# A change to a kernel

A Trainium2 kernel in raw Bass. Each change is traced through the code before it is run; then its result is given, and at the end why.

## The inputs

From the reference program:

~~~python
D_MODEL = 2048
BATCH = 1
SEQ = 256
DEPTH = 1
HEAD_DIM = 128
A_HEADS = 12
DILATED_PATTERNS = ((128, 1), (512, 4), (2048, 16))
B_HEADS = 8
M_HEADS = 4
M_HEAD_DIM = 256
MEM_LEN = 256
A_WIDTH = A_HEADS * HEAD_DIM
B_WIDTH = B_HEADS * HEAD_DIM
M_WIDTH = M_HEADS * M_HEAD_DIM
N_BRANCH = 3
BLK = 128
REL_BUCKETS = 32
REL_MAX_DIST = 2048
EPS = 1e-6
IN_WIDTHS = (A_WIDTH, A_WIDTH, A_WIDTH, A_WIDTH,
             B_WIDTH, B_WIDTH, B_WIDTH, B_WIDTH, B_HEADS,
             M_WIDTH, M_WIDTH, N_BRANCH * D_MODEL)
IN_COLS = 4 * A_WIDTH + 4 * B_WIDTH + B_HEADS + 2 * M_WIDTH + N_BRANCH * D_MODEL
kernel_name = "hybrid_gated_dilated_fox_memory_block"
_drawn_inputs = setup_inputs
def setup_inputs(seed: int = 0) -> dict:
    key = jax.random.key(seed)
    ks = jax.random.split(key, 20)
    f32 = jnp.float32
    def gain(k, shape):
        return 1.0 + 0.02 * jax.random.normal(k, shape, f32)
    return {
        "x": jax.random.normal(ks[0], (BATCH, SEQ, D_MODEL), f32),
        "mem": jax.random.normal(ks[1], (BATCH, MEM_LEN, D_MODEL), f32),
        "norm_g": gain(ks[2], (DEPTH, D_MODEL)),
        "mem_norm_g": gain(ks[3], (DEPTH, D_MODEL)),
        "w_in": jax.random.normal(ks[4], (DEPTH, D_MODEL, IN_COLS), f32) * D_MODEL ** -0.5,
        "b_forget": jnp.linspace(2.0, 6.0, B_HEADS, dtype=f32)[None]
                    + 0.1 * jax.random.normal(ks[5], (DEPTH, B_HEADS), f32),
        "b_gate": 0.02 * jax.random.normal(ks[6], (DEPTH, N_BRANCH, D_MODEL), f32),
        "rel_bias": 0.1 * jax.random.normal(ks[7], (REL_BUCKETS, A_HEADS), f32),
        "q_norm_a": gain(ks[8], (DEPTH, HEAD_DIM)),
        "k_norm_a": gain(ks[9], (DEPTH, HEAD_DIM)),
        "q_norm_b": gain(ks[10], (DEPTH, HEAD_DIM)),
        "k_norm_b": gain(ks[11], (DEPTH, HEAD_DIM)),
        "q_norm_m": gain(ks[12], (DEPTH, M_HEAD_DIM)),
        "k_norm_m": gain(ks[13], (DEPTH, M_HEAD_DIM)),
        "w_mem_kv": jax.random.normal(ks[14], (DEPTH, D_MODEL, 2 * M_WIDTH), f32) * D_MODEL ** -0.5,
        "w_proj_a": jax.random.normal(ks[15], (DEPTH, A_WIDTH, D_MODEL), f32) * A_WIDTH ** -0.5,
        "w_proj_b": jax.random.normal(ks[16], (DEPTH, B_WIDTH, D_MODEL), f32) * B_WIDTH ** -0.5,
        "w_proj_m": jax.random.normal(ks[17], (DEPTH, M_WIDTH, D_MODEL), f32) * M_WIDTH ** -0.5,
        "w_out": jax.random.normal(ks[18], (DEPTH, D_MODEL, D_MODEL), f32) * D_MODEL ** -0.5,
    }
def setup_inputs(seed=0):
    import zlib
    import numpy as np
    out = dict(_drawn_inputs(seed))
    spreads = {}
    factors = {'norm_g': 8.0,
     'mem_norm_g': 8.0,
     'b_gate': 8.0,
     'rel_bias': 8.0,
     'q_norm_a': 8.0,
     'k_norm_a': 8.0,
     'q_norm_b': 8.0,
     'k_norm_b': 8.0,
     'q_norm_m': 8.0,
     'k_norm_m': 8.0}
    for name, (base, spread) in spreads.items():
        noise = np.random.default_rng([zlib.crc32(name.encode()), seed]).standard_normal(out[name].shape)
        drawn = base * np.exp(spread * noise) if base else spread * noise
        out[name] = __import__('jax').numpy.asarray(drawn.astype(out[name].dtype))
    for name, factor in factors.items():
        out[name] = (out[name] * factor).astype(out[name].dtype)
    return out
~~~

## The kernel

This version passes the check below. Parts that the changes do not touch are left out, as marked.

~~~python
import math
import numpy as np
import concourse.bass as bass
from concourse import mybir
from concourse.alu_op_type import AluOpType as ALU
F32 = mybir.dt.float32
F32R = mybir.dt.float32r
ACT = mybir.ActivationFunctionType
AX = mybir.AxisListType
P = 128
D = 2048
S = 256
TT = S // P
KT = D // P
CW = 512
A_HEADS, B_HEADS, M_HEADS, HD, MD = 12, 8, 4, 128, 256
AW, BW, MW = A_HEADS * HD, B_HEADS * HD, M_HEADS * MD
A0 = 0
B0 = 4 * AW
F0 = B0 + 4 * BW
M0 = F0 + B_HEADS
G0 = M0 + 2 * MW
NCOLS = G0 + 3 * D
EPS = 1e-6
MASKED = 1e30
LK = 4
UK = 2
RING = 4
CU = KT // UK
BODY_U = 4 * CU
PROJ_K = (MW // P, AW // P, BW // P)
MERGE_U = 3 * CU + sum(PROJ_K) // UK
M_GROUPS = MW // CW
A_GROUPS = AW // CW
B_GROUPS = BW // CW
AB_GROUPS = A_GROUPS + B_GROUPS
GROUPS = M_GROUPS + AB_GROUPS
NCH = D // CW
OZ_M, OZ_A, OZ_B = 0, PROJ_K[0], PROJ_K[0] + PROJ_K[1]
SEG = 3 * P
S_SCORES = (0, 1)
S_PROBT = (9, 10)
S_PV = 14
S_QT, S_KT = 15, 23
S_OZT = 20
U_Z = (2, 3)
U_LOGITS = (3, 5)
U_PROBS = (4, 6)
U_COPY = (12, 13)
U_OZ = (17, 18)
U_SQ = (10, 18)
U_NORM = (13, 21)
U_EVAC = (18, 26)
U_SPLIT = (23, 24)
U_V = (27, 28)
def last_use(slot, n):
    return max(x for x in range(n) if x % RING == slot)
def x_evac(s):
    return {0: (0,), 1: (1, 2), 2: (3, 4), 3: (5, 6), 4: (7,)}.get(s, ())
def hybrid_block(nc, x, mem, norm_g, mem_norm_g, w_in, b_forget, b_gate, rel_bias,
                 q_norm_a, k_norm_a, q_norm_b, k_norm_b, q_norm_m, k_norm_m,
                 w_mem_kv, w_proj_a, w_proj_b, w_proj_m, w_out, consts, onehot, out):
    def sb(name, shape, dt=F32):
        return nc.alloc_sbuf_tensor(name, shape, dt)
# ... lines 65 to 70 left out
    group = sb("group", [P, 8 * 1024])
    def part(at, n):
        return group[:, at:at + n]
    qT = part(0, 1024).rearrange("p (b s) -> p b s", b=4)
    kT = part(1024, 1024).rearrange("p (b s) -> p b s", b=4)
    v_sb = part(2048, 1024).rearrange("p (t c) -> p t c", t=TT)
    silz = part(3072, 1024).rearrange("p (t c) -> p t c", t=TT)
    qn = part(4096, 1024).rearrange("p (t c) -> p t c", t=TT)
    probs = part(5120, 4 * SEG).rearrange("p (h c) -> p h c", h=4)
    probs_m = part(5120, 1024).rearrange("p (h t c) -> p h t c", h=2, t=TT)
    bias = part(5120 + 4 * SEG, 4 * SEG).rearrange("p (h c) -> p h c", h=4)
    mem_sb = part(0, 2 * D).rearrange("p (t c) -> p t c", t=TT)
    waste = part(3 * D, D)
    fbT = part(5120, S)[0:B_HEADS]
    gates = [part(1024 * i, 1024).rearrange("p (t c) -> p t c", t=TT) for i in range(3)]
    merged, product = silz, qn
    gate_b = part(5120 + 4 * SEG, 3 * CW).rearrange("p (i c) -> p i c", i=3)
    res = [part(0, 1024), part(1024, 1024), part(5120, 1024), part(5120 + 4 * SEG, 1024)]
    res = [r.rearrange("p (t c) -> p t c", t=TT) for r in res]
    cst = sb("cst", [P, P + S + S])
    ident = cst[:, 0:P]
    tri = cst[:, P:P + S]
    causal = cst[:, P + S:P + 2 * S]
    oh = sb("oh", [33, SEG])
    rel = sb("rel", [33, A_HEADS])
    dvec = oh[0:A_HEADS, :]
    gains = sb("gains", [P, 8])
    gq = sb("gq", [P, AB_GROUPS + 2])
    gk = sb("gk", [P, AB_GROUPS + 2])
    gcur = sb("gcur", [P, 2])
    wf = sb("wf", [P, KT, B_HEADS])
    wf_hi, wf_lo = (o[:, 0, 0:KT * B_HEADS].rearrange("p (k h) -> p k h", k=KT) for o in ozT)
    bf = sb("bf", [P, B_HEADS])
    ls = [sb(f"ls{i}", [P, TT, B_HEADS]) for i in range(8)]
    ccol = sb("ccol", [P, TT, B_HEADS])
    half = sb("half", [P, 8])
    gx = sb("gx", [P, KT])
    gm = sb("gm", [P, KT])
    ssx = sb("ssx", [P, 4])
    msx = sb("msx", [P, 4])
    rsx = sb("rsx", [P, 4])
    hrx = sb("hrx", [P, TT])
    ss = sb("ss", [P, 8])
    ms = sb("ms", [P, 8])
    rs = sb("rs", [P, 8])
    rmin = sb("rmin", [P, 8])
    den = sb("den", [P, 8])
    inv = sb("inv", [P, 8])
    spare = sb("spare", [P, 2])
    rden = sb("rden", [P, 8])
    rel_dram = nc.dram_tensor("rel_by_distance", (A_HEADS, SEG), F32, kind="Internal").ap()
    bias_dram = nc.dram_tensor("bias_tiles", (AB_GROUPS, P, 4, SEG), F32, kind="Internal").ap()
    acc = [[nc.alloc_psum_tensor(f"acc{c}{t}", [P, CW], F32) for t in range(TT)] for c in range(2)]
    side = [nc.alloc_psum_tensor(f"side{i}", [P, CW], F32) for i in range(4)]
    x_banks = side + acc[1] + side[0:2]
    sem = nc.alloc_semaphore
    load_in = [sem(f"load_in{i}") for i in range(RING)]
    x_in = [sem(f"x_in{i}") for i in range(TT)]
    gx_in, mem_in = sem("gx_in"), sem("mem_in")
    ident_in, cst_in = sem("ident_in"), sem("cst_in")
    small_in, wf_in = sem("small_in"), sem("wf_in")
    hi_done, lo_done, unit_used = sem("hi_done"), sem("lo_done"), sem("unit_used")
    chunk_taken = sem("chunk_taken")
    scores_done, logits_done, probs_done = sem("scores_done"), sem("logits_done"), sem("probs_done")
    probT_done, probT_copied, pv_done = sem("probT_done"), sem("probT_copied"), sem("pv_done")
    inv_done, rden_done, oz_done = sem("inv_done"), sem("rden_done"), sem("oz_done")
    ozT_done, oz_hi, oz_lo = sem("ozT_done"), sem("oz_hi"), sem("oz_lo")
    squares, sums, means, roots = sem("squares"), sem("sums"), sem("means"), sem("roots")
    qkT_done, qkT_evac = sem("qkT_done"), sem("qkT_evac")
    z_tanh, gains_set = sem("z_tanh"), sem("gains_set")
    bias_in, bias_out = sem("bias_in"), sem("bias_out")
    gb_in, gate_tanh = sem("gb_in"), sem("gate_tanh")
    mixed, mergedT_done, m_hi, m_lo = sem("mixed"), sem("mergedT_done"), sem("m_hi"), sem("m_lo")
    res_in, out_sem = sem("res_in"), sem("out_sem")
    pre = {n: sem("pre_" + n) for n in (
        "half rel gains sumx meanx rootx halfx xT x_hi x_lo wf_hi wf_lo dvec dvec_sb dvec_out "
        "summ meanm rootm mTp mT_hi mT_lo "
        "fbT fbT_sb fb v0 v1 vneg e u ln c1 c2 c3 c4 lf wtri ccol ccol_sb crow fbias").split()}
    def at(n, k):
        return n + k
    x_v = x.rearrange("b (t p) d -> (b t) p d", p=P)
    mem_v = mem.rearrange("b (t p) d -> (b t) p d", p=P)
    out_v = out.rearrange("b (t p) d -> (b p) t d", p=P)
    x_c = x.rearrange("b (t p) d -> (b p) t d", p=P)
    w_in_v = w_in.rearrange("l (p k) n -> (l p) k n", k=KT)
    w_kv_v = w_mem_kv.rearrange("l (p k) n -> (l p) k n", k=KT)
    w_pa = w_proj_a.rearrange("l (k p) n -> (l p) k n", p=P)
    w_pb = w_proj_b.rearrange("l (k p) n -> (l p) k n", p=P)
    w_pm = w_proj_m.rearrange("l (k p) n -> (l p) k n", p=P)
    w_o = w_out.rearrange("l (k p) n -> (l p) k n", p=P)
    def body_chunks(kind, b):
        if kind == "m":
            return [(w_in_v[:, :, M0:], b * CW), (w_kv_v, b * CW), (w_kv_v[:, :, MW:], b * CW),
                    (w_in_v[:, :, M0 + MW:], b * CW)]
        if kind == "a":
            return [(w_in_v[:, :, A0 + i * AW:], b * CW) for i in range(4)]
        return [(w_in_v[:, :, B0 + i * BW - A_GROUPS * CW:], b * CW) for i in range(4)]
    block = nc.Block()
    with block as block:
        @block.sync
        def _(sp):
# ... lines 172 to 174 left out
            def load(view, col, k, slot):
                sp.dma_start(raw[:, slot], view[:, k:k + LK, bass.ds(col, CW)]).then_inc(load_in[slot], 16)
            def loads(chunks, u0, before):
                i = 0
                for view, col, tiles in chunks:
                    for k in range(0, tiles, LK):
# ... lines 181 to 191 left out
                        if before is None and i == 3:
                            sp.dma_start(cst[:, P:], consts[:, P:]).then_inc(cst_in, 16)
                        i += 1
            def body(kind, b, u0, before):
                loads([(w, c, KT) for w, c in body_chunks(kind, b)], u0, before)
# ... lines 197 to 204 left out
            def merge(n, first, u0, before):
                c = (n - first) * CW
                views = [(w_in_v[:, :, G0 + i * D:], KT) for i in (2, 0, 1)]
                views += [(w_pm, PROJ_K[0]), (w_pa, PROJ_K[1]), (w_pb, PROJ_K[2])]
                loads([(w[:, :, first * CW:], c, tiles) for w, tiles in views], u0, before)
# ... lines 210 to 233 left out
        def _(act):
            def hi(u0, s, lc, before=BODY_U):
                ld = s // 2
                slot = ld % RING
                act.wait_ge(load_in[slot], at(16 * lc[slot], 16 * (ld // RING + 1)))
                if s >= RING:
                    act.wait_ge(unit_used, at(u0, s - RING + 1))
                elif not (isinstance(u0, int) and u0 == 0):
                    act.wait_ge(unit_used, at(u0, last_use(s, before) - before + 1))
                act.activation(whi[:, s % RING], raw[:, slot, UK * (s % 2):UK * (s % 2) + UK], ACT.Copy)\
                   .then_inc(hi_done, 1)
# ... lines 245 to 253 left out
            act.dma_start(oh[:], onehot).then_inc(small_in, 16)
            act.dma_start(bf[:], b_forget.to_broadcast([P, B_HEADS])).then_inc(small_in, 16)
            act.wait_ge(gx_in, 32)
            act.activation(spare[:, 0:1], gx[:, 0:1], ACT.Tanh)
            def tokens_hi(j):
                act.wait_ge(pre["xT"], j + 1)
                for i in range(2):
                    k = 2 * j + i
                    o = act.activation(hT[0][:, k], x_banks[j][:, i * S:(i + 1) * S], ACT.Copy, scale=gx[:, k:k + 1])
                o.then_inc(pre["x_hi"], 1)
            def beside_first(s):
                if s in (12, 13):
                    t = s - 12
                    if t:
                        act.wait_ge(pre["summ"], t)
                    act.activation(waste, mem_sb[:, t], ACT.Square, accum_out=ssx[:, 2 + t:3 + t])\
                       .then_inc(pre["summ"], 1)
                if s == 1:
                    with nc.allow_non_contiguous_dma(reason="eight columns, once"):
                        act.dma_start(wf[:], w_in_v[:, :, F0:F0 + B_HEADS]).then_inc(wf_in, 16)
                for r in range(2):
                    for j in range(4):
                        if s == 7 + 3 * r + j // 2:
                            act.wait_ge(pre["mTp"], 4 * r + j + 1)
                            for i in range(2):
                                k = 8 * r + 2 * j + i
                                o = act.activation(mT[0][:, k], side[j][:, i * S:(i + 1) * S], ACT.Copy,
                                                   scale=gm[:, k:k + 1])
                            o.then_inc(pre["mT_hi"], 1)
                if s == 9:
                    act.wait_ge(wf_in, 16)
                    act.activation(wf_hi, wf[:], ACT.Copy).then_inc(pre["wf_hi"], 1)
                if s == 17:
                    act.wait_ge(pre["vneg"], 1)
                    act.activation(ls[3][:], ls[2][:], ACT.Exp).then_inc(pre["e"], 1)
                if s == 15:
                    act.wait_ge(pre["dvec"], 1)
                    act.activation(dvec, side[2][0:A_HEADS, 0:SEG], ACT.Copy).then_inc(pre["dvec_sb"], 1)
                    act.wait_ge(pre["dvec_sb"], 1)
                    act.dma_start(rel_dram, dvec).then_inc(pre["dvec_out"], 16)
                if s == 19:
                    act.wait_ge(pre["u"], 1)
                    act.activation(ls[5][:], ls[4][:], ACT.Ln).then_inc(pre["ln"], 1)
                if s == 18:
                    act.wait_ge(pre["dvec_out"], 16)
                    for g in range(A_GROUPS):
                        for c0, n, d0 in ((0, 2 * P, 0), (P, P, 2 * P)):
                            src = bass.AP(rel_dram.tensor, g * 4 * SEG + P - 1 + c0, [[SEG, 4], [-1, P], [1, n]])
                            act.dma_start(bias_dram[g, :, :, d0:d0 + n].rearrange("p h c -> h p c"), src)\
                               .then_inc(bias_out, 16)
                if s in (27, 31):
                    i = (27, 31).index(s)
                    act.wait_ge(pre["fbias"], i + 1)
                    act.dma_start(bias_dram[A_GROUPS + i], bias).then_inc(bias_out, 16)
            def square(kind, w, c, norm, t):
                act.wait_ge(unit_used, CU * c + CU)
                if isinstance(norm, int) and norm == 1:
                    act.wait_ge(pre["rootm"], 1)
                if isinstance(norm, int) and norm == 0:
                    act.wait_ge(pre["rootx"], 1)
                else:
                    act.wait_ge(qkT_done, at(2 * norm, 0))
                r = t + (TT if kind == "m" and w else 0)
                act.activation(qn[:, t], acc[w][t][:], ACT.Square, scale=rsx[:, r:r + 1]).then_inc(squares, 1)
            def z_post(g, t):
                act.wait_ge(unit_used, BODY_U * g + BODY_U)
                if isinstance(g, int) and g == 0:
                    act.wait_ge(pre["halfx"], 1)
                else:
                    act.wait_ge(ozT_done, at(2 * g, 0))
                act.activation(silz[:, t], acc[1][t][:], ACT.Tanh, scale=hrx[:, t:t + 1]).then_inc(z_tanh, 1)
            def evac(kind, norm, which, bank, g):
# ... lines 326 to 331 left out
                act.wait_ge(pre["gains"], 1)
                ps = side[2 + bank]
                if kind == "m":
                    for i in range(2):
                        o = act.activation(dst[:, 2 * bank + i], ps[:, i * S:(i + 1) * S], ACT.Copy,
                                           scale=(gq, gk)[which][:, AB_GROUPS + i:AB_GROUPS + i + 1])
                else:
                    act.wait_ge(gains_set, at(g, 1 - M_GROUPS))
                    o = act.activation(dst[:, 2 * bank:2 * bank + 2], ps[:], ACT.Copy,
                                       scale=gcur[:, which:which + 1])
                o.then_inc(qkT_evac, 1)
            def exps(kind, a, step):
                act.wait_ge(logits_done, at(2 * a, step + 1))
                if kind == "m":
                    if a > 0:
                        act.wait_ge(pv_done, 2 * a)
                    for t in range(TT):
                        i = 2 * step + t
                        o = act.activation(probs_m[:, step, t], side[step][:, t * S:(t + 1) * S], ACT.Exp,
                                           bias=rmin[:, i:i + 1], scale=-1.0, accum_out=den[:, i:i + 1])
                else:
                    for h in (2 * step, 2 * step + 1):
                        for i, c0, n in ((2 * h, 0, 2 * P), (2 * h + 1, 2 * P, P)):
                            o = act.activation(probs[:, h, c0:c0 + n], probs[:, h, c0:c0 + n], ACT.Exp,
                                               bias=rmin[:, i:i + 1], scale=-1.0, accum_out=den[:, i:i + 1])
                o.then_inc(probs_done, 1)
            def split_oz(k0, a, bank):
                act.wait_ge(ozT_done, at(2 * a, bank + 1))
                act.wait_ge(pre["fb"], 1)
                act.activation(ozT[0][:, bass.ds(k0 + 2 * bank, 2)], side[bank][:], ACT.Copy).then_inc(oz_hi, 1)
            def attention(kind, a, k0, s):
                if s in U_PROBS:
                    exps(kind, a, U_PROBS.index(s))
                if s in U_SPLIT:
                    split_oz(k0, a, U_SPLIT.index(s))
            def body(kind, g, b, lc, attn):
                u0 = g * BODY_U
                for s in range(BODY_U):
                    if attn is None:
                        for j in x_evac(s):
                            tokens_hi(j)
                    hi(u0, s, lc)
                    if attn is None:
                        beside_first(s)
                    else:
                        if s in U_Z:
                            z_post(attn[1], U_Z.index(s))
                        attention(*attn, s)
                    for w in range(2):
                        for t in range(TT):
                            if s == U_SQ[w] + t:
                                square(kind, w, 4 * g + w, 2 * g + w, t)
                            if s == U_EVAC[w] + t:
                                evac(kind, 2 * g + w, w, t, g)
                    if attn is not None and kind == "ab" and s == 11:
                        if not (isinstance(b, int) and b == 0):
                            act.wait_ge(logits_done, at(2 * g, 0))
                            act.dma_start(bias, bias_dram[bass.ds(b, 1)].rearrange("g p h c -> (g p) h c"))\
                               .then_inc(bias_in, 16)
                        else:
                            act.wait_ge(bias_out, 16 * (2 * A_GROUPS + B_GROUPS))
                            act.dma_start(bias, bias_dram[0]).then_inc(bias_in, 16)
            per = 2 * CU // RING
            body("m", 0, 0, [0] * 4, None)
# ... lines 396 to 403 left out
            def merged_split(n, bank):
                act.wait_ge(mergedT_done, at(2 * n, bank + 1))
                act.wait_ge(unit_used, M_GROUPS * BODY_U)
                act.activation(mT[0][:, bass.ds(4 * n + 2 * bank, 2)], side[bank][:], ACT.Copy).then_inc(m_hi, 1)
            def merge(n, attn):
                lc = [base[s] + n * merge_l[s] for s in range(RING)]
                for s in range(MERGE_U):
# ... lines 411 to 417 left out
                    if s == 7:
# ... lines 419 to 423 left out
                        else:
                            act.wait_ge(chunk_taken, 2 * (4 * GROUPS + 6 * n))
                            for i, src in enumerate((2, 0, 1)):
                                act.dma_start(gate_b[:, i], b_gate[0, src:src + 1, bass.ds(n * CW, CW)]
                                              .to_broadcast([P, CW])).then_inc(gb_in, 16)
                    for i in range(3):
                        for t in range(TT):
# ... lines 431 to 455 left out
        def _(dve):
            def lo(u0, s):
                dve.wait_ge(hi_done, at(u0, s + 1))
                dve.tensor_tensor(wlo[:, s % RING], raw[:, (s // 2) % RING, UK * (s % 2):UK * (s % 2) + UK],
                                  whi[:, s % RING].bitcast(F32), ALU.subtract).then_inc(lo_done, 1)
            def chain(name, n, ins):
                ins.then_inc(pre[name], 1)
                dve.wait_ge(pre[name], n)
            for t in range(TT):
# ... lines 465 to 468 left out
                dve.tensor_tensor_reduce(out=waste, in0=xr, in1=xr, scale=1.0, scalar=0.0, op0=ALU.mult,
                                         op1=ALU.add, accum_out=ssx[:, t:t + 1]).then_inc(pre["sumx"], 1)
            dve.wait_ge(gx_in, 32)
            def tokens_lo(j):
                dve.wait_ge(pre["x_hi"], j + 1)
                for i in range(2):
                    k = 2 * j + i
                    o = dve.scalar_tensor_tensor(hT[1][:, k], x_banks[j][:, i * S:(i + 1) * S], gx[:, k:k + 1],
                                                 hT[0][:, k].bitcast(F32), ALU.mult, ALU.subtract)
                o.then_inc(pre["x_lo"], 1)
            def norm_sums(g, norm, kind):
                heads, dim = (4, HD) if kind == "ab" else (2, MD)
                dve.wait_ge(squares, at(2 * norm, 2))
                dve.reduce_sum(ss[:, 0:2 * heads], qn.rearrange("p t (h d) -> p (t h) d", d=dim), AX.X)\
                   .then_inc(sums, 1)
                dve.wait_ge(sums, at(norm, 1))
                dve.tensor_scalar(ms[:, 0:2 * heads], ss[:, 0:2 * heads], 1.0 / dim, EPS, ALU.mult, ALU.add)\
                   .then_inc(means, 1)
            def normalise(kind, norm, w, t):
                heads, dim = (4, HD) if kind == "ab" else (2, MD)
                dve.wait_ge(roots, at(norm, 1))
                if isinstance(norm, int) and norm == 1:
                    dve.wait_ge(pre["rootm"], 1)
                r = rs[:, t * heads:(t + 1) * heads].rearrange("p (h o) -> p h o", o=1).to_broadcast([P, heads, dim])
                x = t + (TT if kind == "m" and w else 0)
                dve.scalar_tensor_tensor(qn[:, t].rearrange("p (h d) -> p h d", d=dim),
                                         acc[w][t][:].rearrange("p (h d) -> p h d", d=dim), rsx[:, x:x + 1], r,
                                         ALU.mult, ALU.mult).then_inc(chunk_taken, 1)
            def silu(g, t):
                dve.wait_ge(z_tanh, at(2 * g, t + 1))
                dve.scalar_tensor_tensor(silz[:, t], silz[:, t], 1.0, acc[1][t][:], ALU.add, ALU.mult)\
                   .then_inc(chunk_taken, 1)
            def logits(kind, a, step):
                dve.wait_ge(scores_done, at(2 * a, step + 1))
                if kind == "m":
                    dve.tensor_reduce(rmin[:, 2 * step:2 * step + 2], side[step][:].rearrange("p (t c) -> p t c", t=TT),
                                      AX.X, ALU.min).then_inc(logits_done, 1)
                    return
                dve.wait_ge(bias_in, at(16 * (a - M_GROUPS), 16))
                dve.wait_ge(pv_done, at(2 * a, 0))
                dve.wait_ge(pre["crow"], 2)
                dve.memset(spare[:, step:step + 1], 0.0)
                for h in (2 * step, 2 * step + 1):
                    for i, c0, n in ((2 * h, 0, 2 * P), (2 * h + 1, 2 * P, P)):
                        o = dve.tensor_tensor_reduce(out=probs[:, h, c0:c0 + n], in0=side[h][:, c0:c0 + n],
                                                     in1=bias[:, h, c0:c0 + n], scale=1.0, scalar=3e38,
                                                     op0=ALU.add, op1=ALU.min, accum_out=rmin[:, i:i + 1])
                o.then_inc(logits_done, 1)
            def copy_probT(kind, a, step):
                dve.wait_ge(probT_done, at(2 * a, step + 1))
                if kind == "m":
                    o = dve.tensor_copy(probs_m[:, step].rearrange("p t c -> p (t c)"), side[step][:])
                else:
                    for h in (2 * step, 2 * step + 1):
                        o = dve.tensor_copy(probs[:, h], side[h][:, 0:SEG])
                o.then_inc(probT_copied, 1)
            def half_inverse(kind, a):
                n = 8 if kind == "ab" else 4
                dve.wait_ge(probs_done, at(2 * a, 2))
                dve.reciprocal(inv[:, 0:n], den[:, 0:n]).then_inc(inv_done, 1)
                dve.wait_ge(inv_done, at(a, 1))
                for t in range(TT):
                    first = t if kind == "m" else 1 - t
                    o = dve.tensor_scalar(rden[:, first:n:2], inv[:, first:n:2], hrx[:, t:t + 1], None, ALU.mult)
                o.then_inc(rden_done, 1)
            def gate_output(kind, a, step):
# ... lines 535 to 537 left out
                for j in range(2):
                    for t in range(TT):
# ... lines 540 to 547 left out
                        o = dve.scalar_tensor_tensor(silz[:, t, c0:c0 + n], ps, rden[:, i:i + 1],
                                                     silz[:, t, c0:c0 + n], ALU.mult, ALU.mult)
                o.then_inc(oz_done, 1)
            def split_oz(k0, a, bank):
                dve.wait_ge(oz_hi, at(2 * a, bank + 1))
                dve.tensor_tensor(ozT[1][:, bass.ds(k0 + 2 * bank, 2)], side[bank][:].rearrange("p (k s) -> p k s", k=2),
                                  ozT[0][:, bass.ds(k0 + 2 * bank, 2)].bitcast(F32), ALU.subtract).then_inc(oz_lo, 1)
            def attention(kind, a, k0, s):
                if s in U_LOGITS:
                    logits(kind, a, U_LOGITS.index(s))
                if s in U_COPY:
                    copy_probT(kind, a, U_COPY.index(s))
                if s == U_COPY[1] + 1:
                    half_inverse(kind, a)
                if s in U_OZ:
                    gate_output(kind, a, U_OZ.index(s))
                if s in U_SPLIT:
                    split_oz(k0, a, U_SPLIT.index(s))
            def forget_bias(i):
                for h in range(4):
                    hh = 4 * i + h
                    ps = side[h // 2]
                    c0 = (h % 2) * S
                    dve.scalar_tensor_tensor(bias[:, h, 0:2 * P], ps[:, c0:c0 + 2 * P], ccol[:, 1, hh:hh + 1],
                                             causal[:, 0:2 * P], ALU.subtract, ALU.add)
                    o = dve.scalar_tensor_tensor(bias[:, h, 2 * P:], ps[:, c0:c0 + P], ccol[:, 0, hh:hh + 1],
                                                 causal[:, P:], ALU.subtract, ALU.add)
                o.then_inc(pre["fbias"], 1)
            def forget_rows(i):
                for h in range(4):
                    hh = 4 * i + h
                    dve.tensor_scalar(probs[:, h, 0:2 * P], tri, ls[7][:, 0, hh:hh + 1], None, ALU.mult)
                    o = dve.tensor_scalar(probs[:, h, 2 * P:], tri[:, 0:P], ls[7][:, 1, hh:hh + 1], None, ALU.mult)
                o.then_inc(pre["wtri"], 1)
            def beside_first(s):
                if s == 4:
                    dve.wait_ge(pre["sumx"], TT)
                    dve.tensor_scalar(msx[:, 0:2], ssx[:, 0:2], 1.0 / D, EPS, ALU.mult, ALU.add)\
                       .then_inc(pre["meanx"], 1)
                    dve.wait_ge(small_in, 16 * 9)
                    for i in range(AB_GROUPS):
                        c = 0 if i < A_GROUPS else 2
                        dve.tensor_scalar(gq[:, i:i + 1], gains[:, c:c + 1], -HD ** -0.5, None, ALU.mult)
                        dve.tensor_copy(gk[:, i:i + 1], gains[:, c + 1:c + 2])
                    dve.tensor_scalar(gq[:, AB_GROUPS:], gains[:, 4:6], -MD ** -0.5, None, ALU.mult)
                    dve.tensor_copy(gk[:, AB_GROUPS:], gains[:, 6:8]).then_inc(pre["gains"], 1)
                if s == 14:
                    dve.wait_ge(pre["summ"], TT)
                    dve.tensor_scalar(msx[:, 2:4], ssx[:, 2:4], 1.0 / D, EPS, ALU.mult, ALU.add)\
                       .then_inc(pre["meanm"], 1)
                if s == 8:
                    dve.wait_ge(pre["rootx"], 1)
                    dve.tensor_scalar(hrx[:], rsx[:, 0:2], 0.5, None, ALU.mult).then_inc(pre["halfx"], 1)
                if s == 9:
                    dve.wait_ge(pre["wf_hi"], 1)
                    dve.tensor_tensor(wf_lo, wf[:], wf_hi.bitcast(F32), ALU.subtract).then_inc(pre["wf_lo"], 1)
                for r in range(2):
                    for j in range(4):
# ... lines 606 to 613 left out
                if s == 14:
                    dve.wait_ge(pre["fbT"], 1)
                    dve.tensor_copy(fbT, side[0][0:B_HEADS, 0:S]).then_inc(pre["fbT_sb"], 1)
                if s == 16:
                    dve.wait_ge(pre["fb"], 1)
                    for t in range(TT):
                        o = dve.scalar_tensor_tensor(ls[0][:, t], side[1][:, t * B_HEADS:(t + 1) * B_HEADS],
                                                     rsx[:, t:t + 1], bf[:], ALU.mult, ALU.add)
                    chain("v0", 1, o)
                    chain("v1", 1, dve.tensor_scalar(ls[1][:], ls[0][:], -1.0, None, ALU.mult))
                    dve.tensor_tensor(ls[2][:], ls[0][:], ls[1][:], ALU.min).then_inc(pre["vneg"], 1)
                if s == 18:
                    dve.wait_ge(pre["e"], 1)
                    dve.tensor_scalar(ls[4][:], ls[3][:], 1.0, None, ALU.add).then_inc(pre["u"], 1)
                if s == 20:
                    dve.wait_ge(pre["ln"], 1)
                    chain("c2", 1, dve.tensor_scalar(ls[1][:], ls[4][:], -1.0, None, ALU.add))
                    chain("c2", 2, dve.tensor_tensor(ls[2][:], ls[3][:], ls[1][:], ALU.subtract))
                    chain("c2", 3, dve.reciprocal(ls[6][:], ls[4][:]))
                    chain("c2", 4, dve.tensor_tensor(ls[1][:], ls[2][:], ls[6][:], ALU.mult))
                    chain("c2", 5, dve.tensor_tensor(ls[2][:], ls[1][:], ls[5][:], ALU.add))
                    chain("c2", 6, dve.tensor_scalar(ls[6][:], ls[0][:], 0.0, None, ALU.min))
                    chain("c2", 7, dve.tensor_tensor(ls[7][:], ls[6][:], ls[2][:], ALU.subtract))
                    dve.tensor_copy(ls[3][:], ls[7][:]).then_inc(pre["lf"], 1)
                    dve.wait_ge(pre["lf"], 1)
                    dve.wait_ge(cst_in, 16)
                    dve.wait_ge(pre["summ"], TT)
                    forget_rows(0)
                if s == 23:
                    dve.wait_ge(pre["ccol"], 1)
                    dve.tensor_copy(ccol[:].rearrange("p t h -> p (t h)"), side[0][:, 0:TT * B_HEADS])\
                       .then_inc(pre["ccol_sb"], 1)
                if s == 26:
                    dve.wait_ge(pre["crow"], 1)
                    dve.wait_ge(pre["ccol_sb"], 1)
                    forget_bias(0)
                if s == 27:
                    forget_rows(1)
                if s == 31:
                    dve.wait_ge(pre["crow"], 2)
                    dve.wait_ge(bias_out, 16 * (2 * A_GROUPS + 1))
                    forget_bias(1)
            def body(kind, g, attn, b=None):
                u0 = g * BODY_U
                for s in range(BODY_U):
                    if attn is None:
                        for j in x_evac(s):
                            tokens_lo(j)
                    lo(u0, s)
                    if s == 9 and kind == "ab":
                        dve.wait_ge(qkT_evac, at(4 * g, 0))
                        dve.wait_ge(pre["gains"], 1)
                        dve.tensor_copy(gcur[:, 0:1], gq[:, bass.ds(b, 1)])
                        dve.tensor_copy(gcur[:, 1:2], gk[:, bass.ds(b, 1)]).then_inc(gains_set, 1)
                    if attn is None:
                        beside_first(s)
                    else:
                        for t in range(TT):
                            if s == U_Z[t] + 1:
                                silu(attn[1], t)
                        attention(*attn, s)
                    for w in range(2):
                        if s == U_SQ[w] + 1:
                            norm_sums(g, 2 * g + w, kind)
                        for t in range(TT):
                            if s == U_NORM[w] + t:
                                normalise(kind, 2 * g + w, w, t)
                    if s in U_V:
                        t = U_V.index(s)
                        dve.wait_ge(unit_used, at(u0, 3 * CU))
                        if attn is not None:
                            dve.wait_ge(pv_done, at(2 * g, 0))
                        else:
                            dve.wait_ge(pre["summ"], TT)
                        r = t + (TT if kind == "m" else 0)
                        dve.tensor_scalar(v_sb[:, t], acc[0][t][:], rsx[:, r:r + 1], None, ALU.mult)\
                           .then_inc(chunk_taken, 1)
# ... lines 691 to 697 left out
            def mix_last(n, t, c):
                dve.wait_ge(unit_used, m0 + n * MERGE_U + MERGE_U)
                dve.wait_ge(gate_tanh, at(6 * n, 6))
                dve.wait_ge(mixed, at(4 * n, 2))
                dve.scalar_tensor_tensor(product[:, t], gates[2][:, t], 1.0, acc[1][t][:], ALU.add, ALU.mult)\
                   .then_inc(chunk_taken, 1)
                dve.wait_ge(chunk_taken, at(2 * c, t + 1))
                dve.tensor_tensor(merged[:, t], merged[:, t], product[:, t], ALU.add).then_inc(mixed, 1)
            def merged_split(n, bank):
                dve.wait_ge(m_hi, at(2 * n, bank + 1))
                dve.tensor_tensor(mT[1][:, bass.ds(4 * n + 2 * bank, 2)], side[bank][:].rearrange("p (k s) -> p k s", k=2),
                                  mT[0][:, bass.ds(4 * n + 2 * bank, 2)].bitcast(F32), ALU.subtract).then_inc(m_lo, 1)
            def merge(n, attn):
                u0, c = m0 + n * MERGE_U, c0 + 6 * n
                for s in range(MERGE_U):
# ... lines 713 to 733 left out
                    if s in (30, 31):
# ... lines 735 to 741 left out
                        dve.scalar_tensor_tensor(merged[:, t], gates[0][:, t], 1.0, acc[1][t][:],
                                                 ALU.add, ALU.mult).then_inc(chunk_taken, 1)
                    if s in (36, 37):
                        t = s - 36
                        dve.wait_ge(unit_used, at(u0, MERGE_U - PROJ_K[2] // UK))
                        dve.wait_ge(gate_tanh, at(6 * n, 4))
                        dve.scalar_tensor_tensor(product[:, t], gates[1][:, t], 1.0, acc[0][t][:],
                                                 ALU.add, ALU.mult).then_inc(chunk_taken, 1)
                        dve.wait_ge(chunk_taken, at(2 * c, 9 + t))
                        dve.tensor_tensor(merged[:, t], merged[:, t], product[:, t], ALU.add).then_inc(mixed, 1)
            merge(0, ("ab", GROUPS - 1, OZ_A + 4 * (AB_GROUPS - 1)))
            with dve.Fori(1, NCH) as n:
# ... lines 754 to 756 left out
            def result(n, t):
                dve.wait_ge(unit_used, u0 + (n + 1) * CU)
                dve.wait_ge(res_in, 16 * NCH)
                dve.scalar_tensor_tensor(res[n][:, t], acc[n % 2][t][:], 0.5, res[n][:, t], ALU.mult, ALU.add)\
                   .then_inc(chunk_taken, 1)
# ... lines 762 to 772 left out
        def _(pe):
            def unit(u0, s, x_pair, k, banks, first, last):
                pe.wait_ge(lo_done, at(u0, s + 1))
                for j in range(UK):
                    for t in range(TT):
                        tok = slice(t * P, (t + 1) * P)
                        hi, lo = x_pair[0][:, k + j, tok], x_pair[1][:, k + j, tok]
                        pe.matmul(banks[t][:], hi, whi[:, s % RING, j], start=first and j == 0, stop=False)
                        pe.matmul(banks[t][:], hi, wlo[:, s % RING, j], start=False, stop=False)
                        o = pe.matmul(banks[t][:], lo, whi[:, s % RING, j], start=False, stop=last and j == UK - 1)
                o.then_inc(unit_used, 1)
            def chunk_free(c):
                pe.wait_ge(chunk_taken, at(2 * c, -2))
            def transposes(banks, src, done):
                for blk in range(4):
                    for t in range(TT):
                        c0 = (blk % 2) * S + t * P
                        o = pe.transpose(banks[blk // 2][:, c0:c0 + P], src[:, t, blk * P:(blk + 1) * P], ident)
                    if blk % 2:
                        o.then_inc(done, 1)
            def scores(kind, a, step):
                pe.wait_ge(qkT_evac, at(4 * a, 4))
                if isinstance(a, int) and a == 0:
                    pe.wait_ge(pre["fbias"], 2)
                else:
                    pe.wait_ge(oz_lo, at(2 * a, 0))
                if kind == "m":
                    for t in range(TT):
                        for i in range(2):
                            o = pe.matmul(side[step][:, t * S:(t + 1) * S], qT[:, 2 * step + i, t * P:(t + 1) * P],
                                          kT[:, 2 * step + i], start=i == 0, stop=i == 1)
                else:
                    for h in (2 * step, 2 * step + 1):
                        pe.matmul(side[h][:, 0:S], qT[:, h, P:S], kT[:, h], start=True, stop=True)
                        o = pe.matmul(side[h][:, S:SEG], qT[:, h, 0:P], kT[:, h, 0:P], start=True, stop=True)
                o.then_inc(scores_done, 1)
            def probT(kind, a, step):
# ... lines 810 to 866 left out
            def beside_first(s):
                if s == 1:
                    for t in range(TT):
                        tokens_T(t, range(6, 8))
                if s in (6, 9):
                    r = (6, 9).index(s)
                    pe.wait_ge(mem_in, 16 * TT)
                    pe.wait_ge(*((pre["mT_lo"], 4) if r else (pre["x_lo"], 8)))
                    for k in range(8 * r, 8 * r + 8):
                        bank = side[(k % 8) // 2]
                        for t in range(TT):
                            mk = mem_sb[:, t].rearrange("p (i k) -> p k i", k=KT)
                            c0 = (k % 2) * S + t * P
                            o = pe.transpose(bank[:, c0:c0 + P], mk[:, k], ident)
                        if k % 2:
                            o.then_inc(pre["mTp"], 1)
                if s == 12:
                    pe.wait_ge(pre["mT_lo"], 8)
                    pe.wait_ge(pre["wf_lo"], 1)
                    for k in range(KT):
                        dst = side[0][0:B_HEADS, 0:S]
                        pe.matmul(dst, wf_hi[:, k], hT[0][:, k], start=k == 0, stop=False)
                        pe.matmul(dst, wf_hi[:, k], hT[1][:, k], start=False, stop=False)
                        o = pe.matmul(dst, wf_lo[:, k], hT[0][:, k], start=False, stop=k == KT - 1)
                    o.then_inc(pre["fbT"], 1)
                if s == 13:
                    pe.wait_ge(small_in, 16 * 9)
                    pe.wait_ge(pre["rel"], 1)
                    pe.matmul(side[2][0:A_HEADS, 0:SEG], rel[:], oh[:], start=True, stop=True)\
                      .then_inc(pre["dvec"], 1)
                if s == 15:
                    pe.wait_ge(pre["fbT_sb"], 1)
                    for t in range(TT):
                        o = pe.transpose(side[1][:, t * B_HEADS:(t + 1) * B_HEADS], fbT[:, t * P:(t + 1) * P],
                                         ident[0:B_HEADS, 0:B_HEADS])
                    o.then_inc(pre["fb"], 1)
                    pe.wait_ge(pre["dvec_sb"], 1)
                if s == 22:
                    pe.wait_ge(cst_in, 16)
                    pe.wait_ge(pre["lf"], 1)
                    pe.matmul(side[0][:, 0:B_HEADS], tri[:, 0:P], ls[7][:, 0], start=True, stop=True)
                    pe.matmul(side[0][:, B_HEADS:2 * B_HEADS], tri[:, P:S], ls[7][:, 0], start=True, stop=False)
                    pe.matmul(side[0][:, B_HEADS:2 * B_HEADS], tri[:, 0:P], ls[7][:, 1], start=False, stop=True)\
                      .then_inc(pre["ccol"], 1)
                if s in (24, 29):
                    i = (24, 29).index(s)
                    pe.wait_ge(pre["wtri"], i + 1)
                    pe.wait_ge(*((pre["ccol_sb"], 1) if i == 0 else (pre["fbias"], 1)))
                    for h in range(4):
                        c0 = (h % 2) * S
                        pe.matmul(side[h // 2][:, c0:c0 + S], tri[:, P:S], probs[:, h, 0:S], start=True, stop=False)
                        o = pe.matmul(side[h // 2][:, c0 + P:c0 + S], tri[:, P:S], probs[:, h, S:SEG],
                                      start=False, stop=True)
                    o.then_inc(pre["crow"], 1)
            def body(kind, g, attn):
                u0 = g * BODY_U
                for s in range(BODY_U):
                    w = s // CU
                    if attn is None:
                        beside_first(s)
                    else:
                        attention(*attn, s)
                    for i in range(2):
                        if s == (S_QT, S_KT)[i]:
                            pe.wait_ge(chunk_taken, at(8 * g, 2 * i + 2))
                            if attn is not None:
                                pe.wait_ge(probT_copied, at(2 * g, 0))
                            if i or attn is not None:
                                pe.wait_ge(qkT_evac, at(4 * g, 2 * i))
                            transposes(side[2:4], qn, qkT_done)
                    if s % CU == 0 and (attn is not None or w >= 2):
                        chunk_free(4 * g + w)
                    if attn is None and s < CU:
                        pe.wait_ge(pre["x_lo"], s + 1)
                    x_pair = hT
                    if kind == "m" and w in (1, 2):
                        x_pair = mT
                        if attn is None and s == CU:
                            pe.wait_ge(pre["mT_lo"], 4)
                        if attn is None and s == CU + CU // 2:
                            pe.wait_ge(pre["mT_lo"], 8)
                    unit(u0, s, x_pair, UK * (s % CU), acc[w % 2], s % CU == 0, s % CU == CU - 1)
# ... lines 949 to 984 left out
_INS = ["x", "mem", "norm_g", "mem_norm_g", "w_in", "b_forget", "b_gate", "rel_bias", "q_norm_a", "k_norm_a",
# ... lines 986 to 988 left out
    causal = np.where(c - P > p, MASKED, 0.0)
# ... lines 990 to 1003 left out
def kernel(**inputs):
# ... lines 1005 to 1012 left out
    for name, value in named:
        a = _np.ascontiguousarray(value)
        arrays[f"in_{name}_dram"] = a
        args.append(nc.dram_tensor(f"in_{name}_dram", a.shape, _mybir.dt.from_np(a.dtype), kind="ExternalInput").ap())
    out = nc.dram_tensor("out_dram", (1, S, D), F32, kind="ExternalOutput").ap()
# ... lines 1018 to 1021 left out
~~~

## The check

Each version is built for the chip and then run in the instruction-level simulator with its race detector on. The run must end, and the outputs must be finite and agree with the reference within bounds. A version can fail by a data race, a semaphore race, a deadlock, NaN or inf, wrong values, a read of memory that it has not written, or a refusal by the build. The simulator fills memory that was never written with NaN and refuses most reads of bytes that still belong to an earlier tile.

## Change 1, to the kernel above

~~~diff
--- before.py
+++ after.py
@@ -82,6 +82,7 @@
     mem_sb = part(0, 2 * D).rearrange("p (t c) -> p t c", t=TT)
     waste = part(3 * D, D)
     fbT = part(5120, S)[0:B_HEADS]
+    cT = part(5120, S)[0:B_HEADS]
     gates = [part(1024 * i, 1024).rearrange("p (t c) -> p t c", t=TT) for i in range(3)]
     merged, product = silz, qn
     gate_b = part(5120 + 4 * SEG, 3 * CW).rearrange("p (i c) -> p i c", i=3)
@@ -119,6 +120,7 @@
     spare = sb("spare", [P, 2])
     rden = sb("rden", [P, 8])
     rel_dram = nc.dram_tensor("rel_by_distance", (A_HEADS, SEG), F32, kind="Internal").ap()
+    crow_dram = nc.dram_tensor("forget_sums", (B_HEADS, S), F32, kind="Internal").ap()
     bias_dram = nc.dram_tensor("bias_tiles", (AB_GROUPS, P, 4, SEG), F32, kind="Internal").ap()
     acc = [[nc.alloc_psum_tensor(f"acc{c}{t}", [P, CW], F32) for t in range(TT)] for c in range(2)]
     side = [nc.alloc_psum_tensor(f"side{i}", [P, CW], F32) for i in range(4)]
@@ -145,7 +147,7 @@
     pre = {n: sem("pre_" + n) for n in (
         "half rel gains sumx meanx rootx halfx xT x_hi x_lo wf_hi wf_lo dvec dvec_sb dvec_out "
         "summ meanm rootm mTp mT_hi mT_lo "
-        "fbT fbT_sb fb v0 v1 vneg e u ln c1 c2 c3 c4 lf wtri ccol ccol_sb crow fbias").split()}
+        "fbT fbT_sb fb v0 v1 vneg e u ln c1 c2 c3 c4 lf ccol ccol_sb crow_sb crow_out crow_in fbias").split()}
     def at(n, k):
         return n + k
     x_v = x.rearrange("b (t p) d -> (b t) p d", p=P)
@@ -301,10 +303,18 @@
                             src = bass.AP(rel_dram.tensor, g * 4 * SEG + P - 1 + c0, [[SEG, 4], [-1, P], [1, n]])
                             act.dma_start(bias_dram[g, :, :, d0:d0 + n].rearrange("p h c -> h p c"), src)\
                                .then_inc(bias_out, 16)
-                if s in (27, 31):
-                    i = (27, 31).index(s)
-                    act.wait_ge(pre["fbias"], i + 1)
-                    act.dma_start(bias_dram[A_GROUPS + i], bias).then_inc(bias_out, 16)
+                if s == 25:
+                    act.wait_ge(pre["crow_sb"], 1)
+                    act.dma_start(crow_dram, cT).then_inc(pre["crow_out"], 16)
+                if s == 27:
+                    act.wait_ge(pre["crow_out"], 16)
+                    for i in range(B_GROUPS):
+                        act.dma_start((bias, probs)[i][:, :, 0:S], crow_dram[4 * i:4 * i + 4].rearrange("(o h) c -> o h c", o=1)
+                                      .to_broadcast([P, 4, S])).then_inc(pre["crow_in"], 16)
+                if s == 31:
+                    for i in range(B_GROUPS):
+                        act.wait_ge(pre["fbias"], 2 * i + 2)
+                        act.dma_start(bias_dram[A_GROUPS + i], (bias, probs)[i]).then_inc(bias_out, 16)
             def square(kind, w, c, norm, t):
                 act.wait_ge(unit_used, CU * c + CU)
                 if isinstance(norm, int) and norm == 1:
@@ -345,6 +355,8 @@
                 if kind == "m":
                     if a > 0:
                         act.wait_ge(pv_done, 2 * a)
+                    else:
+                        act.wait_ge(bias_out, 16 * (2 * A_GROUPS + B_GROUPS))
                     for t in range(TT):
                         i = 2 * step + t
                         o = act.activation(probs_m[:, step, t], side[step][:, t * S:(t + 1) * S], ACT.Exp,
@@ -506,7 +518,6 @@
                     return
                 dve.wait_ge(bias_in, at(16 * (a - M_GROUPS), 16))
                 dve.wait_ge(pv_done, at(2 * a, 0))
-                dve.wait_ge(pre["crow"], 2)
                 dve.memset(spare[:, step:step + 1], 0.0)
                 for h in (2 * step, 2 * step + 1):
                     for i, c0, n in ((2 * h, 0, 2 * P), (2 * h + 1, 2 * P, P)):
@@ -564,21 +575,18 @@
                 if s in U_SPLIT:
                     split_oz(k0, a, U_SPLIT.index(s))
             def forget_bias(i):
+                tile = (bias, probs)[i]
                 for h in range(4):
                     hh = 4 * i + h
-                    ps = side[h // 2]
-                    c0 = (h % 2) * S
-                    dve.scalar_tensor_tensor(bias[:, h, 0:2 * P], ps[:, c0:c0 + 2 * P], ccol[:, 1, hh:hh + 1],
-                                             causal[:, 0:2 * P], ALU.subtract, ALU.add)
-                    o = dve.scalar_tensor_tensor(bias[:, h, 2 * P:], ps[:, c0:c0 + P], ccol[:, 0, hh:hh + 1],
+                    o = dve.scalar_tensor_tensor(tile[:, h, 2 * P:], tile[:, h, 0:P], ccol[:, 0, hh:hh + 1],
                                                  causal[:, P:], ALU.subtract, ALU.add)
                 o.then_inc(pre["fbias"], 1)
-            def forget_rows(i):
+                dve.wait_ge(pre["fbias"], 2 * i + 1)
                 for h in range(4):
                     hh = 4 * i + h
-                    dve.tensor_scalar(probs[:, h, 0:2 * P], tri, ls[7][:, 0, hh:hh + 1], None, ALU.mult)
-                    o = dve.tensor_scalar(probs[:, h, 2 * P:], tri[:, 0:P], ls[7][:, 1, hh:hh + 1], None, ALU.mult)
-                o.then_inc(pre["wtri"], 1)
+                    o = dve.scalar_tensor_tensor(tile[:, h, 0:2 * P], tile[:, h, 0:2 * P], ccol[:, 1, hh:hh + 1],
+                                                 causal[:, 0:2 * P], ALU.subtract, ALU.add)
+                o.then_inc(pre["fbias"], 1)
             def beside_first(s):
                 if s == 4:
                     dve.wait_ge(pre["sumx"], TT)
@@ -635,24 +643,16 @@
                     chain("c2", 6, dve.tensor_scalar(ls[6][:], ls[0][:], 0.0, None, ALU.min))
                     chain("c2", 7, dve.tensor_tensor(ls[7][:], ls[6][:], ls[2][:], ALU.subtract))
                     dve.tensor_copy(ls[3][:], ls[7][:]).then_inc(pre["lf"], 1)
-                    dve.wait_ge(pre["lf"], 1)
-                    dve.wait_ge(cst_in, 16)
-                    dve.wait_ge(pre["summ"], TT)
-                    forget_rows(0)
                 if s == 23:
                     dve.wait_ge(pre["ccol"], 1)
                     dve.tensor_copy(ccol[:].rearrange("p t h -> p (t h)"), side[0][:, 0:TT * B_HEADS])\
                        .then_inc(pre["ccol_sb"], 1)
-                if s == 26:
-                    dve.wait_ge(pre["crow"], 1)
+                    dve.tensor_copy(cT, side[1][0:B_HEADS, 0:S]).then_inc(pre["crow_sb"], 1)
+                if s in (29, 30):
+                    dve.wait_ge(pre["crow_in"], 16 * B_GROUPS)
                     dve.wait_ge(pre["ccol_sb"], 1)
-                    forget_bias(0)
-                if s == 27:
-                    forget_rows(1)
-                if s == 31:
-                    dve.wait_ge(pre["crow"], 2)
-                    dve.wait_ge(bias_out, 16 * (2 * A_GROUPS + 1))
-                    forget_bias(1)
+                    dve.wait_ge(cst_in, 16)
+                    forget_bias(s - 29)
             def body(kind, g, attn, b=None):
                 u0 = g * BODY_U
                 for s in range(BODY_U):
@@ -793,7 +793,7 @@
             def scores(kind, a, step):
                 pe.wait_ge(qkT_evac, at(4 * a, 4))
                 if isinstance(a, int) and a == 0:
-                    pe.wait_ge(pre["fbias"], 2)
+                    pe.wait_ge(pre["crow_sb"], 1)
                 else:
                     pe.wait_ge(oz_lo, at(2 * a, 0))
                 if kind == "m":
@@ -906,18 +906,10 @@
                     pe.wait_ge(pre["lf"], 1)
                     pe.matmul(side[0][:, 0:B_HEADS], tri[:, 0:P], ls[7][:, 0], start=True, stop=True)
                     pe.matmul(side[0][:, B_HEADS:2 * B_HEADS], tri[:, P:S], ls[7][:, 0], start=True, stop=False)
-                    pe.matmul(side[0][:, B_HEADS:2 * B_HEADS], tri[:, 0:P], ls[7][:, 1], start=False, stop=True)\
+                    pe.matmul(side[0][:, B_HEADS:2 * B_HEADS], tri[:, 0:P], ls[7][:, 1], start=False, stop=True)
+                    pe.matmul(side[1][0:B_HEADS, 0:S], ls[7][:, 0], tri, start=True, stop=False)
+                    pe.matmul(side[1][0:B_HEADS, P:S], ls[7][:, 1], tri[:, 0:P], start=False, stop=True)\
                       .then_inc(pre["ccol"], 1)
-                if s in (24, 29):
-                    i = (24, 29).index(s)
-                    pe.wait_ge(pre["wtri"], i + 1)
-                    pe.wait_ge(*((pre["ccol_sb"], 1) if i == 0 else (pre["fbias"], 1)))
-                    for h in range(4):
-                        c0 = (h % 2) * S
-                        pe.matmul(side[h // 2][:, c0:c0 + S], tri[:, P:S], probs[:, h, 0:S], start=True, stop=False)
-                        o = pe.matmul(side[h // 2][:, c0 + P:c0 + S], tri[:, P:S], probs[:, h, S:SEG],
-                                      start=False, stop=True)
-                    o.then_inc(pre["crow"], 1)
             def body(kind, g, attn):
                 u0 = g * BODY_U
                 for s in range(BODY_U):
~~~

### Trace

1. Hunks in the diff's order.
 - `cT = part(5120, S)[0:B_HEADS]`: a second name for columns 5120..5375 of `group`, partitions 0..7, shared with `fbT` and the start of `probs`.
 - `crow_dram` (8, 256) is added in DRAM.
 - The names `wtri` and `crow` leave `pre`; `crow_sb`, `crow_out`, `crow_in` enter.
 - ACT `beside_first`: at s=25 it stores `cT`, at s=27 it makes two broadcast loads into `bias` and `probs`, at s=31 two stores to `bias_dram`.
 - ACT `exps`, kind m, a=0: a wait on `bias_out`.
 - DVE `logits`: the `crow` wait goes.
 - DVE `forget_bias` works in SBUF on `(bias, probs)[i]`; `forget_rows` goes.
 - DVE `beside_first`: s=20 loses `forget_rows(0)` and three waits; s=23 gains the `cT` copy; s=29 and 30 run `forget_bias`.
 - PE `scores`: a=0 waits on `crow_sb` instead of `fbias`.
 - PE `beside_first`: s=22 gains two matmuls into `side[1]`; the matmuls at s=24 and 29 go.

2. Do the new matmuls compute the same sums? `tri` is [128, 256]. The old `ccol` lines use `tri[:, 0:P]` for the running sum inside a token tile and `tri[:, P:S]` to add all of tile 0 to tile 1. The first new matmul gives out[h, c] = sum over k of `ls[7][k,0,h]` * `tri[k,c]` for c in 0..255. The second adds tile 1 through `tri[:, 0:P]` at columns 128..255. The removed `forget_rows` products, summed over partitions, gave the same numbers in every partition. Shapes: stationary [128, 8], moving [128, 256], output [8, 256] at partition 0, within a 2 KiB bank. Both operands are fp32 SBUF tiles already used by PE in the `ccol` lines.

3. Accumulation in `side[1]`: the first matmul has `start=True` and covers columns 0..255; the second has `start=False` on 128..255, whose bits the first has set, so it adds. The Trainium skill's PSUM page says that a start clears the bits of its own bank only, and the two `side[0]` groups lie in another bank. This holds.

4. Is `side[1]` free at s=22? Its last contents were the `fb` transposes at s=15, read by DVE at s=16 in the op chained on `v0`. PE at s=22 waits on `lf`, incremented by DVE at s=20 after that chain. Earlier contents were the mem transposes, closed by `pe.wait_ge(pre["mT_lo"], 8)` at s=12.

5. Increment on `ccol`: it moves from the third matmul to the fifth. The Trainium skill's TensorE page states that matmuls complete in program order, so `dve.wait_ge(pre["ccol"], 1)` at s=23 covers both banks. DVE then copies `side[0]` to `ccol` and `side[1][0:8, 0:256]` to `cT`; PSUM reads by VectorE are legal.

6. Does `cT` overwrite live `fbT`? `fbT` is read by PE at s=15, ending in `fb`; DVE waits on `fb` at s=16, before s=23. `qn` ends at column 5120, so the ACT squares and `normalise` do not reach it.

7. Store and reload. ACT at s=25 waits `crow_sb` 1 and stores (8, 256). At s=27 it waits `crow_out` 16, the full count of the single DMA. The two loads read rows 0..3 and 4..7, viewed as [1, 4, 256] and broadcast to [128, 4, 256], into [128, 4, 256] slices at a row step of 384. The load into `probs` overwrites `cT`, whose reader, the store, has landed. The last dim is contiguous and each destination element is named once.

8. Do the loads hit an older writer? `waste` is 6144..8191, covering all of `bias` and the end of `probs`. DVE's `waste` writes end before its `sumx` wait at s=4. ACT's Squares at s=12 and 13 raise `summ` to 2, and DVE waits for 2 at s=14. DVE's `crow_sb` comes at s=23, and ACT issues the loads only after waiting through it. The removed `summ` wait at s=20 is therefore not needed for this order; `mem_sb` stops at 4096.

9. `forget_bias`. DVE at s=29 waits `crow_in` 32, which is both loads complete; no partial count is used. It also waits `ccol_sb` and `cst_in`, so `causal` and `ccol` are written. i=0: four ops write columns 256..383 from columns 0..127 with `ccol[:, 0]`, the last raising `fbias` to 1; wait 1; four ops rewrite columns 0..255 in place with `ccol[:, 1]`, raising it to 2. i=1: heads 4..7 in `probs`, increments to 3 and 4, wait 3. Could the in-place pass destroy an input of the first pass? The wait between them closes it, since the last op carries the increment and VectorE is strict FIFO. The formula matches the old one: row minus column plus `causal`, same slices. The two SBUF tensor inputs both start at partition 0, so no quadrant mismatch arises.

10. Final stores. ACT at s=31 waits `fbias` 2 then 4, and stores `bias` to index 3 and `probs` to index 4. `bias_out` totals 6 + 2 DMAs, 128; A_GROUPS=3 and B_GROUPS=2 give 16 * 8 = 128 in the waits. The removed wait of 112 guarded reuse of a single `bias` tile, and now two tiles are used.

11. Later writers of those tiles. `probs_m` occupies 5120..6143. ACT writes it first in `exps` for a=0, after waiting `bias_out` 128, so the store has read it. `copy_probT` follows through `probT_done`; the `probT` lines are left out. For a=1 ACT has already waited. The next load into `bias` waits 128 at `b == 0`. DVE `logits` of kind ab writes `probs` after `bias_in`, which comes from that load, so the removed `crow` wait is covered.

12. `scores` for a=0 writes `side[0]` and `side[1]`. Last readers are the two copies at s=23; `crow_sb` is on the second, and FIFO places the first before it. Since `forget_bias` no longer reads PSUM, dropping `fbias` loses nothing there. `side[2]` and `side[3]` are not written by kind m scores.

13. Can the queues lock? ACT at s=25 needs DVE s=23, which needs `hi` 24 (already issued) and PE s=22, which needs `lf` from s=20. ACT's `hi(25)` needs units 0..21, which PE issues before its s=22 wait. DVE s=29 needs `hi(29)` and the loads issued at ACT s=27. ACT s=31 needs DVE s=30, which needs `hi(30)`; DVE's `v_sb` at 27 and 28 needs unit 23. ACT's `evac` at s=26 and 27 needs PE s=23, which needs DVE s=21 and 22. No cycle.

14. Names: no printed line still uses `wtri` or `crow`. Partly left-out functions could, but nothing printed suggests it. Semaphores grow by one; the named ones stay far below 256.

15. Weighing: no fault found. The riskiest new access is keeping the second forget bias in `probs`, which attention reuses; the `bias_out` wait in `exps` at a=0 closes it. The forecast is that the version passes, with the remaining doubt in left-out lines and the builder's handling of the broadcast view.

Verdict before the run: it passes the check (chance of passing: 90 in 100).

### Result

The version passed the check.

## Why change 1 passed

A near version failed with a data race:

~~~text
RaceCondition: Single-core race (core 0)
WRITE(group) without proper synchronization with prior op READ(group) which is DVE instruction #109, but this WRITE is only synchronized with DVE instructions through #102.
Prior Instruction I-2264 : DVE TensorScalarPtr wait:S[cst_in]>=16 out=[dt.float32@group_set+6912:[[8192, 128], [1, 128]]] in=[dt.float32@group_set+6656:[[8192, 128], [1, 128]], dt.float32@ccol_set:[[16, 128], [1, 1]], dt.float32@cst_set+512:[[640, 128], [1, 128]]] op0=AluOpType.subtract reverse0=False op1=AluOpType.add reverse1=False apply_transpose=False is_tensor_scalar_addr=False is_scalar_tensor_tensor=True is_tensor_tensor_scan=False negate_second_output=False 
[cut]
~~~

From that version to this one:

~~~diff
--- before.py
+++ after.py
@@ -314,5 +314,5 @@
                 if s == 31:
                     for i in range(B_GROUPS):
-                        act.wait_ge(pre["fbias"], i + 1)
+                        act.wait_ge(pre["fbias"], 2 * i + 2)
                         act.dma_start(bias_dram[A_GROUPS + i], (bias, probs)[i]).then_inc(bias_out, 16)
             def square(kind, w, c, norm, t):
@@ -581,4 +581,6 @@
                     o = dve.scalar_tensor_tensor(tile[:, h, 2 * P:], tile[:, h, 0:P], ccol[:, 0, hh:hh + 1],
                                                  causal[:, P:], ALU.subtract, ALU.add)
+                o.then_inc(pre["fbias"], 1)
+                dve.wait_ge(pre["fbias"], 2 * i + 1)
                 for h in range(4):
                     hh = 4 * i + h
~~~

The tightest place is `forget_bias`. It now builds each tile in place. The first four ops read `tile[:, h, 0:P]` to fill `tile[:, h, 2 * P:]`, and the next four overwrite `tile[:, h, 0:2 * P]`. The lines `o.then_inc(pre["fbias"], 1)` and `dve.wait_ge(pre["fbias"], 2 * i + 1)` put a semaphore wait between the reads and the overwrites.

The near version lacked both lines. Its message names the first-pass op of `bias`, head 0: `bias` begins at 5120 + 4 * 384 = 6656, so the op reads 6656 and writes 6912. A later write to `group` was synchronised with DVE only through #102, not #109. The message is cut before that write; it is likely the head-0 in-place op.

The rule comes from the message and the repair: program order on DVE did not count as ordering there. The Trainium skill's VectorE page also says that its drain does not make a same-engine read-after-write safe; it does not say so for an overwrite after a read. Whether a chip would go wrong in the near version is not run.

The extra increment makes four in all, so ACT waits on `2 * i + 2`, that is 2 and 4. With the old `i + 1`, the first store could have left after the first pass alone.

The trace in hindsight. The forecast was right. Step 9 decided it: it asked whether the in-place pass could destroy an input of the first pass and closed that with the `fbias` wait, the same lines whose absence raced in the near version. Step 10 recounts correctly: waits of 2 and 4, and 6 + 2 DMAs giving 16 * 8 = 128.

The `probT` lines in step 11, and step 14's remark on partly left-out functions, rested on unseen code. The result settles for the simulator the doubts about left-out lines and the broadcast view; it settles nothing about the chip.

To carry over. When a change makes a VectorE pass overwrite in place a tile that an earlier VectorE pass reads, look for a semaphore wait between the two passes. Then recount every wait on that semaphore, since the added increment moves the value that means finished.
